# Last-quarter saves of the gates block split into smaller DMAs, and the mask load of the recurrence block moved to the scalar engine's queue

A Trainium2 kernel in raw Bass, reviewed for correctness before it was run.

## The reference

~~~python
import math
import jax, jax.numpy as jnp
from jax import lax
import numpy as np
D_MODEL = 1024
BATCH = 1
SEQ = 2048
DEPTH = 1
HEAD_DIM = 64
MIX_WIDTH = D_MODEL
RWKV_WIDTH = MIX_WIDTH // 2
ATTN_WIDTH = MIX_WIDTH - RWKV_WIDTH
RWKV_HEADS = RWKV_WIDTH // HEAD_DIM
ATTN_Q_HEADS = ATTN_WIDTH // HEAD_DIM
ATTN_KV_HEADS = 2
ATTN_GROUP = ATTN_Q_HEADS // ATTN_KV_HEADS
DECAY_LORA = 64
ICLR_LORA = 64
GATE_LORA = 128
N_DIRS = 2
WINDOW = 128
BLOCK = 128
REL_BUCKETS = 32
REL_MAX_DIST = 128
D_FF = ((8 * D_MODEL // 3 + 127) // 128) * 128
CONV_WIDTH = 3
NORM_EPS = 1e-6
LNX_EPS = 64e-5
RWKV_SPLITS = [RWKV_WIDTH, 2 * RWKV_WIDTH, 3 * RWKV_WIDTH,
               3 * RWKV_WIDTH + DECAY_LORA, 3 * RWKV_WIDTH + DECAY_LORA + ICLR_LORA]
RWKV_COLS = 3 * RWKV_WIDTH + DECAY_LORA + ICLR_LORA + GATE_LORA
KV_COLS = ATTN_KV_HEADS * HEAD_DIM
ATTN_COLS = ATTN_WIDTH + 2 * KV_COLS
N_IN = RWKV_COLS + ATTN_COLS
kernel_name = "hybrid_rwkv7_swa_convglu_encoder"
def rms_norm(x, g, eps=NORM_EPS):
    xf = x.astype(jnp.float32)
    y = xf * lax.rsqrt(jnp.mean(xf * xf, axis=-1, keepdims=True) + eps)
    return (y * g.astype(jnp.float32)).astype(x.dtype)
def t5_bucket(rel):
    nb = REL_BUCKETS // 2
    max_exact = nb // 2
    ret = jnp.where(rel > 0, nb, 0)
    n = jnp.abs(rel)
    large = max_exact + (jnp.log(jnp.maximum(n, 1).astype(jnp.float32) / max_exact)
                         / math.log(REL_MAX_DIST / max_exact) * (nb - max_exact)).astype(jnp.int32)
    large = jnp.minimum(large, nb - 1)
    return ret + jnp.where(n < max_exact, n, large)
def rwkv7_step(S, inp):
    r, w, k, v, a, b = inp
    sa = jnp.einsum('dbhvk,dbhk->dbhv', S, a)
    S = S * w[..., None, :] + sa[..., None] * b[..., None, :] + v[..., :, None] * k[..., None, :]
    y = jnp.einsum('dbhvk,dbhk->dbhv', S, r)
    return S, y
def rwkv7_bidir(p, mu_prev, mu_next, w0, w2, a0, a2, g2, k_k, k_a, r_k, lnx_w, lnx_b):
    B, T, _ = p.shape
    H, N, C = RWKV_HEADS, HEAD_DIM, RWKV_WIDTH
    pf = p.astype(jnp.float32)
    prev = jnp.pad(pf, ((0, 0), (1, 0), (0, 0)))[:, :-1]
    nxt = jnp.pad(pf, ((0, 0), (0, 1), (0, 0)))[:, 1:]
    pf = pf + mu_prev * (prev - pf) + mu_next * (nxt - pf)
    r, k, v, xw, xa, xg = jnp.split(pf, RWKV_SPLITS, axis=-1)
    w_raw = w0[:, None, None, :] + jnp.einsum('btr,drc->dbtc', jnp.tanh(xw), w2)
    decay = jnp.exp(-jnp.exp(-jax.nn.softplus(-w_raw) - 0.5))
    iclr = jax.nn.sigmoid(a0[:, None, None, :] + jnp.einsum('btr,drc->dbtc', xa, a2))
    gate = jax.nn.sigmoid(xg) @ g2
    heads = lambda t: t.reshape(t.shape[:-1] + (H, N))
    kk = heads(k * k_k)
    kk = kk * lax.rsqrt(jnp.sum(kk * kk, axis=-1, keepdims=True) + 1e-12)
    kd = k[None] * (1.0 + (iclr - 1.0) * k_a)
    b = heads(iclr) * kk[None]
    def dirs(t):
        t = jnp.stack([t[0], jnp.flip(t[1], axis=1)])
        return jnp.moveaxis(t, 2, 0)
    shared = lambda t: jnp.broadcast_to(t[None], (N_DIRS,) + t.shape)
    xs = (dirs(shared(heads(r))), dirs(heads(decay)), dirs(heads(kd)),
          dirs(shared(heads(v))), dirs(shared(-kk)), dirs(b))
    S0 = jnp.zeros((N_DIRS, B, H, N, N), jnp.float32)
    _, y = lax.scan(rwkv7_step, S0, xs)
    y = jnp.moveaxis(y, 0, 2)
    y = y[0] + jnp.flip(y[1], axis=1)
    mu = jnp.mean(y, axis=-1, keepdims=True)
    var = jnp.mean(jnp.square(y - mu), axis=-1, keepdims=True)
    y = ((y - mu) * lax.rsqrt(var + LNX_EPS)).reshape(B, T, C) * lnx_w + lnx_b
    bonus = jnp.sum(heads(r) * heads(kd[0] + kd[1]) * r_k, axis=-1, keepdims=True) * heads(v)
    return ((y + bonus.reshape(B, T, C)) * gate).astype(p.dtype)
def banded_attention(q, k, v, q_gain, k_gain, rel_bias, sink):
    B, T, _ = q.shape
    nb = T // BLOCK
    q = rms_norm(q.reshape(B, T, ATTN_Q_HEADS, HEAD_DIM), q_gain)
    k = rms_norm(k.reshape(B, T, ATTN_KV_HEADS, HEAD_DIM), k_gain)
    v = v.reshape(B, T, ATTN_KV_HEADS, HEAD_DIM)
    qb = q.reshape(B, nb, BLOCK, ATTN_KV_HEADS, ATTN_GROUP, HEAD_DIM)
    def windows(t):
        tp = jnp.pad(t, ((0, 0), (BLOCK, BLOCK), (0, 0), (0, 0)))
        tp = tp.reshape(B, nb + 2, BLOCK, ATTN_KV_HEADS, HEAD_DIM)
        return jnp.concatenate([tp[:, :-2], tp[:, 1:-1], tp[:, 2:]], axis=2)
    kw, vw = windows(k), windows(v)
    s = jnp.einsum('bnqhgd,bnkhd->bnhgqk', qb, kw).astype(jnp.float32) * (HEAD_DIM ** -0.5)
    q_off = jnp.arange(BLOCK)[:, None]
    k_off = jnp.arange(3 * BLOCK)[None, :] - BLOCK
    rel = k_off - q_off
    bias = rel_bias[t5_bucket(rel)].astype(jnp.float32)
    bias = jnp.transpose(bias, (2, 0, 1)).reshape(ATTN_KV_HEADS, ATTN_GROUP, BLOCK, 3 * BLOCK)
    k_pos = jnp.arange(nb)[:, None] * BLOCK + k_off
    valid = (jnp.abs(rel) <= WINDOW)[None] & ((k_pos >= 0) & (k_pos < T))[:, None, :]
    s = jnp.where(valid[None, :, None, None], s + bias, -jnp.inf)
    sink_l = sink.astype(jnp.float32).reshape(ATTN_KV_HEADS, ATTN_GROUP)[None, None, :, :, None, None]
    m = jnp.maximum(jnp.max(s, axis=-1, keepdims=True), sink_l)
    pr = jnp.exp(s - m)
    denom = jnp.sum(pr, axis=-1, keepdims=True) + jnp.exp(sink_l - m)
    o = jnp.einsum('bnhgqk,bnkhd->bnqhgd', (pr / denom).astype(v.dtype), vw)
    return o.reshape(B, T, ATTN_WIDTH)
def conv_glu(h, w_up, conv_w, conv_b, w_down):
    T = h.shape[1]
    u = h @ w_up
    pad = CONV_WIDTH // 2
    up = jnp.pad(u, ((0, 0), (pad, pad), (0, 0)))
    u = sum(up[:, i:i + T] * conv_w[i] for i in range(CONV_WIDTH)) + conv_b
    g, val = jnp.split(u, 2, axis=-1)
    return (jax.nn.silu(g) * val) @ w_down
def setup_inputs(seed: int = 0) -> dict:
    key = jax.random.key(seed)
    ks = jax.random.split(key, 26)
    L, C = DEPTH, RWKV_WIDTH
    nrm = lambda k, shape, s: jax.random.normal(k, shape, jnp.float32) * s
    return {
        "x": nrm(ks[0], (BATCH, SEQ, D_MODEL), 1.0),
        "g_mix": 1.0 + nrm(ks[1], (L, D_MODEL), 0.02),
        "w_in": nrm(ks[2], (L, D_MODEL, N_IN), D_MODEL ** -0.5),
        "mu_prev": jax.random.uniform(ks[3], (L, RWKV_COLS), jnp.float32, 0.0, 0.5),
        "mu_next": jax.random.uniform(ks[4], (L, RWKV_COLS), jnp.float32, 0.0, 0.5),
        "w0": jax.random.uniform(ks[5], (L, N_DIRS, C), jnp.float32, -6.5, -1.0),
        "w2": nrm(ks[6], (L, N_DIRS, DECAY_LORA, C), 0.1),
        "a0": nrm(ks[7], (L, N_DIRS, C), 0.3),
        "a2": nrm(ks[8], (L, N_DIRS, ICLR_LORA, C), 0.5 * ICLR_LORA ** -0.5),
        "g2": nrm(ks[9], (L, GATE_LORA, C), GATE_LORA ** -0.5),
        "k_k": 0.85 + nrm(ks[10], (L, C), 0.05),
        "k_a": 1.0 + nrm(ks[11], (L, C), 0.05),
        "r_k": nrm(ks[12], (L, RWKV_HEADS, HEAD_DIM), 0.1),
        "lnx_w": 1.0 + nrm(ks[13], (L, C), 0.02),
        "lnx_b": nrm(ks[14], (L, C), 0.01),
        "q_gain": 1.0 + nrm(ks[15], (L, HEAD_DIM), 0.02),
        "k_gain": 1.0 + nrm(ks[16], (L, HEAD_DIM), 0.02),
        "rel_bias": nrm(ks[17], (REL_BUCKETS, ATTN_Q_HEADS), 0.3),
        "sink": nrm(ks[18], (L, ATTN_Q_HEADS), 0.5),
        "w_out": nrm(ks[19], (L, MIX_WIDTH, D_MODEL), MIX_WIDTH ** -0.5),
        "g_ffn": 1.0 + nrm(ks[20], (L, D_MODEL), 0.02),
        "w_up": nrm(ks[21], (L, D_MODEL, 2 * D_FF), D_MODEL ** -0.5),
        "conv_w": nrm(ks[22], (L, CONV_WIDTH, 2 * D_FF), CONV_WIDTH ** -0.5),
        "conv_b": nrm(ks[23], (L, 2 * D_FF), 0.01),
        "w_down": nrm(ks[24], (L, D_FF, D_MODEL), D_FF ** -0.5),
    }
def reference(x, g_mix, w_in, mu_prev, mu_next, w0, w2, a0, a2, g2, k_k, k_a, r_k, lnx_w, lnx_b,
              q_gain, k_gain, rel_bias, sink, w_out, g_ffn, w_up, conv_w, conv_b, w_down):
    for l in range(DEPTH):
        h = rms_norm(x, g_mix[l])
        proj = h @ w_in[l]
        p_rwkv = proj[..., :RWKV_COLS]
        q = proj[..., RWKV_COLS:RWKV_COLS + ATTN_WIDTH]
        k = proj[..., RWKV_COLS + ATTN_WIDTH:RWKV_COLS + ATTN_WIDTH + KV_COLS]
        v = proj[..., RWKV_COLS + ATTN_WIDTH + KV_COLS:]
        y_rwkv = rwkv7_bidir(p_rwkv, mu_prev[l], mu_next[l], w0[l], w2[l], a0[l], a2[l], g2[l],
                             k_k[l], k_a[l], r_k[l], lnx_w[l], lnx_b[l])
        y_attn = banded_attention(q, k, v, q_gain[l], k_gain[l], rel_bias, sink[l])
        x = x + jnp.concatenate([y_rwkv, y_attn], axis=-1) @ w_out[l]
        x = x + conv_glu(rms_norm(x, g_ffn[l]), w_up[l], conv_w[l], conv_b[l], w_down[l])
    return x
_drawn_inputs = setup_inputs
def setup_inputs(seed=0):
    import zlib
    import numpy as np
    out = dict(_drawn_inputs(seed))
    spreads = {}
    factors = {'g_mix': 3.504,
     'w2': 4.276,
     'lnx_w': 28.062,
     'lnx_b': 60.821,
     'q_gain': 8.0,
     'k_gain': 8.0,
     'rel_bias': 7.87,
     'sink': 8.0,
     'g_ffn': 12.647,
     'conv_b': 24.917}
    for name, (base, spread) in spreads.items():
        noise = np.random.default_rng([zlib.crc32(name.encode()), seed]).standard_normal(out[name].shape)
        drawn = base * np.exp(spread * noise) if base else spread * noise
        out[name] = __import__('jax').numpy.asarray(drawn.astype(out[name].dtype))
    for name, factor in factors.items():
        out[name] = (out[name] * factor).astype(out[name].dtype)
    return out
~~~

## The kernel before

This version passed the check below.

Parts that the change does not touch are left out, as marked.

~~~python
from contextlib import ExitStack
import numpy as np
import concourse.bass as bass
from concourse import mybir
ALU = mybir.AluOpType
ACT = mybir.ActivationFunctionType
AX_X = mybir.AxisListType.X
F32 = mybir.dt.float32
F32R = mybir.dt.float32r
P = 128
T = 2048
DM = 1024
KD = DM // P
NT = 512
TN = T // NT
HD = 64
RW = 512
RU = RW // P
R_TILES = 14
AH = 8
L = 64
NCH = T // L
NB = T // P
FT = 22
EPS = 1e-6
LNX_EPS = 64e-5
KAPPA = float(np.exp(-0.5))
NEG = -1e30
CONST_COLS = dict(ident=128, heads_ones=128, all_ones=128)
MASK_COLS = dict(halves=2, both0=128, both1=128, running0=128, running1=128)
# ... lines 31 to 58 left out
def semaphores(nc, ctx, phase, names):
    return {n: ctx.enter_context(nc.semaphore(f"{phase}_{n}")) for n in names}
# ... lines 61 to 71 left out
STEP = 16
BIAS_COPIES = STEP + P // STEP - 1
# ... lines 74 to 84 left out
def first_block(nc, K):
    QK = AH // 2 + 1
    MT = QK + 1
    ITEMS = TN * MT
    AHEAD = (TN - 1) * MT + 1
    BIAS = {AHEAD: range(0, 2), AHEAD + 1: range(2, 5), AHEAD + 2: range(5, 8)}
    SCALE = {3: range(0, 2), 4: range(2, 5), 5: range(5, 8)}
    HIGH = {4: range(0, 4), 5: range(4, 8)}
    with ExitStack() as ctx:
        sb = lambda n, s, t=F32: ctx.enter_context(nc.sbuf_tensor("first_" + n, s, t))
        ps = lambda n, s: ctx.enter_context(nc.psum_tensor("first_" + n, s, F32))
        S = semaphores(nc, ctx, "first", [
# ... lines 97 to 130 left out
        with nc.Block() as block:
# ... lines 132 to 298 left out
            def _(pool):
# ... lines 300 to 310 left out
                def body(g, n, m):
                    if g + 1 < ITEMS:
                        split(g + 1)
                    if n + 1 < TN and m >= 3:
# ... lines 315 to 317 left out
            def _(dve):
# ... lines 319 to 321 left out
                def added(n, ks):
                    for k in ks:
                        if k == 0:
                            continue
                        done(dve, "x_squared", n * KD + k + 1)
                        if k == 1:
# ... lines 328 to 372 left out
def attention_block(nc, K):
    HH = AH // 2
    HW = HH // 2
    W = 3 * P
    ITEMS = NB * AH
    PB = 2 * HH
    GROUPS = ITEMS // HH
    SCALE, TURN, WEIGH = 5, 7, 9
    with ExitStack() as ctx:
        sb = lambda n, s: ctx.enter_context(nc.sbuf_tensor("attention_" + n, s, F32))
        ps = lambda n, s: ctx.enter_context(nc.psum_tensor("attention_" + n, s, F32))
        S = semaphores(nc, ctx, "attention", [
# ... lines 385 to 397 left out
        ident = K.const("ident")
        items = [(i, i // AH, i % AH // 2 + i % 2 * HH) for i in range(ITEMS)]
        def rows(j):
            return slice(HD * j, HD * j + HD)
# ... lines 402 to 416 left out
        def slots(eng, *stages):
            last = max(lag for lag, _ in stages)
            for i in range(ITEMS + last):
                for lag, stage in stages:
                    if 0 <= i - lag < ITEMS:
                        stage(*items[i - lag])
        with nc.Block() as block:
            @block.sync
            def _(sp):
# ... lines 426 to 428 left out
                for b in range(NB):
                    if b + 2 < NB:
                        load(b + 2)
                    if b == NB - 1:
                        done(sp, "biased", ITEMS)
                        sp.dma_start(K.rwkv_w[:, :, :], K.d["w_rwkv"][0]).then_inc(S["w_in"], 16)
                    for s in range(2):
# ... lines 436 to 491 left out
            def _(act):
# ... lines 493 to 512 left out
                def split(i, b, h):
                    if i == ITEMS - 1:
                        done(act, "w_in", 16)
                        nc.scalar.copy(K.rwkv_hi[:, :, :], K.rwkv_w[:, :, :]).then_inc(S["w_hi"], 1)
# ... lines 517 to 524 left out
            def _(dve):
# ... lines 526 to 555 left out
                def split(i, b, h):
                    if i == ITEMS - 1:
                        done(dve, "w_hi", 1)
                        nc.vector.tensor_tensor(K.rwkv_lo[:, :, :], K.rwkv_w[:, :, :], K.rwkv_hi[:, :, :].bitcast(F32),
# ... lines 560 to 562 left out
def rwkv_project_block(nc, K):
    RKV = 3 * RU
    with ExitStack() as ctx:
        sb = lambda n, s, t=F32: ctx.enter_context(nc.sbuf_tensor("rwkv_project_" + n, s, t))
        S = semaphores(nc, ctx, "rwkv_project", ["padded", "keep_a", "keep_set", "w_in", "w_hi", "w_lo"]
# ... lines 568 to 578 left out
        p_proj = ctx.enter_context(nc.psum_tensor("p_rwkv", [P, 2, TN, NT], F32))
# ... lines 580 to 695 left out
GATES = ("csum0", "b1_0", "kd_0", "kk", "csum1", "b1_1", "kd_1")
GATE = {n: slice(RU * j, RU * j + RU) for j, n in enumerate(GATES)}
def gates_block(nc, K):
    CN = NT // L
    TT = NT // P
    ITEMS = 2 * RU
    RAW_AT = {0: 1, ITEMS + 3: 2, 2 * ITEMS + 3: 3}
    ROOTS_AT = {4: 0, ITEMS + 2: 1, 2 * ITEMS - 1: 2, 3 * ITEMS - 1: 3}
    SUMS_AT = {5: 0, ITEMS + 2: 1, 2 * ITEMS - 1: 2, 3 * ITEMS - 1: 3}
    UNIT_AT = {6: 0, ITEMS + 2: 1, 2 * ITEMS - 1: 2, 3 * ITEMS - 1: 3}
    IRING = 9
    with ExitStack() as ctx:
        sb = lambda n, s: ctx.enter_context(nc.sbuf_tensor("gates_" + n, s, F32))
        ps = lambda n, s: ctx.enter_context(nc.psum_tensor("gates_" + n, s, F32))
        S = semaphores(nc, ctx, "gates", [
            "tok_lora", "iclr_lora", "ss", "csum", "sig", "iclr", "sq", "log", "inv", "row", "kk", "b1",
            "ones", "less", "csum_out", "keep", "kd", "kn", "w_in", "k_in0", "k_in1", "saved0", "saved1"])
        lora = K.lora
        tri = sb("tri", [P, 2, P])
        row = sb("row", [P, T])
        keys = sb("keys", [P, 2, CN, RU, L])
        out = sb("out", [P, 2, CN, len(GATES) * RU, L])
        kk = sb("kk", [P, RU, NT])
        inv = sb("inv", [P, RU, NT])
# ... lines 720 to 727 left out
        by_chunk = lambda ap: ap.rearrange("p (c t) -> p c t", t=L)
        group = lambda name: GATE[name].start
        items = [(n, i, i // RU, i % RU) for n in range(TN) for i in range(ITEMS)]
        def done(eng, name, n):
            if n > 0:
                eng.wait_ge(S[name], n)
        def out_free(eng, n):
            if n >= 2:
                eng.wait_ge(S[f"saved{n % 2}"], 16 * len(GATES) if n % 2 == 0 else 32)
        with nc.Block() as block:
            @block.sync
            def _(sp):
                src = K.rkv.rearrange("c p m t -> p c (m t)")
                dst = K.gates.rearrange("c p m t -> p c (m t)")
                def load(n):
                    sp.dma_start(keys[:, n % 2].rearrange("p c m t -> p c (m t)"),
                                 src[:, n * CN:(n + 1) * CN, RU * L:2 * RU * L]).then_inc(
                        S[f"k_in{n % 2}"], 16)
                load(0)
                load(1)
                for n in range(TN):
                    def save(first, last):
                        at = slice(group(first) * L, (group(last) + RU) * L)
                        sp.dma_start(dst[:, n * CN:(n + 1) * CN, at],
                                     out[:, n % 2, :, group(first):group(last) + RU].rearrange(
                                         "p c m t -> p c (m t)")).then_inc(S[f"saved{n % 2}"], 16)
                    if n == 0:
                        done(sp, "csum_out", RU)
                        save("csum0", "csum0")
                        done(sp, "kd", RU)
                        save("kd_0", "kd_0")
                        done(sp, "kn", 1)
                        save("kk", "kk")
                        done(sp, "csum_out", ITEMS)
                        save("csum1", "csum1")
                        done(sp, "kd", ITEMS)
                        save("kd_1", "kd_1")
                        done(sp, "kk", 1)
                        load(2)
                        done(sp, "b1", RU)
                        save("b1_0", "b1_0")
                        done(sp, "b1", ITEMS)
                        save("b1_1", "b1_1")
                        continue
                    done(sp, "csum_out", n * ITEMS + RU)
                    done(sp, "b1", n * ITEMS + RU)
                    done(sp, "kd", n * ITEMS + RU)
                    done(sp, "kn", n + 1)
                    save("csum0", "kk")
                    done(sp, "csum_out", (n + 1) * ITEMS)
                    done(sp, "b1", (n + 1) * ITEMS)
                    done(sp, "kd", (n + 1) * ITEMS)
                    if n + 2 < TN:
                        done(sp, "kk", n + 1)
                        load(n + 2)
                    save("csum1", "kd_1")
                sp.wait_ge(S["saved0"], 16 * (len(GATES) + 2))
                sp.wait_ge(S["saved1"], 64)
            @block.tensor
            def _(pe):
                def sums(n):
                    done(pe, "sq", n + 1)
                    for u in range(RU):
                        done(pe, "log", (n * RU + u) // 2)
                        pe.matmul(p_ss[:, u % 2], K.const("heads_ones"), inv[:, u], start=True,
                                  stop=True).then_inc(S["ss"], 1)
                def running(g, n, i, d, t):
                    done(pe, "sig", g + 1)
                    done(pe, "csum_out", g - 1)
                    for u in range(RU):
                        mm = pe.matmul(p_csum[:, g % 2, u], sig[:, g % 2, u * P:(u + 1) * P], tri[:, d],
                                       start=True, stop=True)
                    mm.then_inc(S["csum"], 1)
                for g, (n, i, d, j) in enumerate(items):
                    done(pe, "row", n + 1)
                    done(pe, "ones", min(n, 1) + 1)
                    done(pe, "sig", g - 1)
                    at = n * NT + j * P
                    pe.matmul(p_tok[:, g % 2], row[:, at:at + P], lora[:, d], start=True,
                              stop=True).then_inc(S["tok_lora"], 1)
                    done(pe, "iclr", g - 1)
                    pe.matmul(p_iclr[:, g % 2], lora[:, 2 + d, j * P:(j + 1) * P],
# ... lines 810 to 818 left out
            def _(act):
                at = columns_at(MASK_COLS)[0]["running0"][0]
                act.dma_start(tri[:, :, :].rearrange("p d t -> p (d t)"),
                              K.d["masks"][:, at:at + 2 * P]).then_inc(S["w_in"], 16)
                def roots(n):
                    for u in range(0, RU, 2):
# ... lines 825 to 830 left out
                for g, (n, i, d, j) in enumerate(items):
# ... lines 832 to 834 left out
                    done(act, "iclr_lora", g + 1)
                    done(act, "b1", g - IRING + 1)
                    done(act, "keep", g - IRING + 1)
                    nc.scalar.activation(iclr[:, g % IRING], p_iclr[:, g % 2], ACT.Sigmoid,
# ... lines 839 to 845 left out
            def _(pool):
                def raw(n):
                    pool.wait_ge(S[f"k_in{n % 2}"], 16 * (n // 2 + 1))
                    done(pool, "kn", n)
                    for u in range(RU):
                        op = nc.gpsimd.tensor_tensor(
                            by_chunk(kk[:, u]), keys[:, n % 2, :, u, :],
                            K.vec("k_k", u).unsqueeze(2).to_broadcast([P, CN, L]), ALU.mult)
                    op.then_inc(S["kk"], 1)
                    done(pool, "kk", n + 1)
                    nc.gpsimd.tensor_tensor(inv[:, :, :], kk[:, :, :], kk[:, :, :], ALU.mult).then_inc(S["sq"], 1)
                raw(0)
                for g, (n, i, d, u) in enumerate(items):
# ... lines 859 to 862 left out
                    out_free(pool, n)
                    nc.gpsimd.tensor_tensor(out[:, n % 2, :, group(f"b1_{d}") + u, :], by_chunk(iclr[:, g % IRING]),
                                            out[:, n % 2, :, group("kk") + u, :], ALU.mult).then_inc(S["b1"], 1)
            @block.vector
            def _(dve):
# ... lines 868 to 873 left out
                def unit(n):
                    out_free(dve, n)
                    for u in range(RU):
                        done(dve, "inv", (n * RU + u) // 2 + 1)
                        op = nc.vector.tensor_tensor(out[:, n % 2, :, group("kk") + u, :], by_chunk(kk[:, u]),
                                                     by_chunk(inv[:, u]), ALU.mult)
                    op.then_inc(S["kn"], 1)
                def times_k(g, n, i, d, u):
                    done(dve, "keep", g + 1)
                    nc.vector.tensor_tensor(out[:, n % 2, :, group(f"kd_{d}") + u, :],
                                            by_chunk(keep[:, g % 2]), keys[:, n % 2, :, u, :],
                                            ALU.mult).then_inc(S["kd"], 1)
                def sums_out(g, n, i, d, t):
                    done(dve, "csum", g + 1)
                    chunks = P // L
                    nc.vector.tensor_copy(
                        out[:, n % 2, t * chunks:(t + 1) * chunks, GATE[f"csum{d}"], :],
                        p_csum[:, g % 2].rearrange("p u (c t) -> p c u t", t=L)).then_inc(S["csum_out"], 1)
                dve.wait_ge(S["less"], 1)
                copy_row(0)
                for g, (n, i, d, u) in enumerate(items):
# ... lines 895 to 900 left out
                    done(dve, "iclr", g + 1)
                    done(dve, "kd", g - 1)
                    nc.vector.tensor_scalar(keep[:, g % 2], iclr[:, g % IRING], K.vec("k_a", u), less[:, u:u + 1],
                                            ALU.mult, ALU.add).then_inc(S["keep"], 1)
# ... lines 905 to 909 left out
def recurrence_block(nc, K):
    LAG = 8
    RING = LAG + 1
    GROUP = 4
    NG = NCH // GROUP
    BL = 32
    PARTS = (0.31, 0.62, 0.93, 1.0)
    SLOTS = range(-LAG - 1, NCH)
    live = lambda c: 0 <= c < NCH
    TURNS = 3
    turns = lambda c: range(max(0, (c + LAG) * TURNS), min(NCH // 2, (c + LAG + 1) * TURNS))
    with ExitStack() as ctx:
        def sb(n, *s):
            return [ctx.enter_context(nc.sbuf_tensor(f"rec_{n}{d}", [P, *s], F32)) for d in range(2)]
        def one(n, *s):
            return ctx.enter_context(nc.sbuf_tensor("rec_" + n, [P, *s], F32))
        S = {}
        for n in ("in_even", "in_odd", "v_even", "v_odd", "y_even", "y_odd", "raw_even", "raw_odd", "kept_even",
# ... lines 928 to 931 left out
            S[n] = [ctx.enter_context(nc.semaphore(f"rec_{n}{d}")) for d in range(2)]
        G = {n: ctx.enter_context(nc.semaphore("rec_" + n)) for n in
             ("init", "dec_set", "mask_in", "turned", "solved", "returned", "step", "eye_zero", "eye_set", "first_quarter_in")}
        INIT = 6 + 2 * 4
        inp = [K.inp[:, d] for d in range(2)]
# ... lines 937 to 950 left out
        H = sb("H", 2, RU, L)
        ys = sb("ys", 2, RU, L)
        Z = sb("Z", RU, L)
        side = sb("side", RU, L)
        low = sb("low", RU, L)
        E = one("E", 2 * GROUP * RU, BL)
        W = one("W", BL, BL)
        V = one("V", BL, BL)
        part = one("part", BL * BL // 4)
        upper = one("upper", 2 * GROUP * RU, BL)
        lower = one("lower", 2 * GROUP * RU, BL)
        mask_at, mask_cols = columns_at(MASK_COLS)
        masks = one("masks", mask_at["running0"][0])
        mask_of = lambda n: masks[:, mask_at[n][0]:mask_at[n][1]]
        bank = [[ctx.enter_context(nc.psum_tensor(f"rec_bank{j}{d}", [P, RU, P], F32)) for j in range(4)]
                for d in range(2)]
        over_units = lambda m: m.unsqueeze(1).to_broadcast([P, RU, m.shape[-1]])
        at_chunk = lambda c, d: c if d == 0 else NCH - 1 - c
        GROUPS = (("csum", "b1", "kd", "kk"), ("kk", "csum", "b1", "kd"))
        FIRST = (0, 3)
# ... lines 971 to 975 left out
        HALVES = [slice(0, 64), slice(64, 128)]
        DIRS = range(2)
        def done(eng, name, d, n):
            if n > 0:
                eng.wait_ge(S[name][d], n)
        def done_all(eng, name, n):
            if n > 0:
                eng.wait_ge(G[name], n)
        costs = [2 * (BL - 1 - b) * (b + 1) + 60 for b in range(BL - 1)]
        share = np.cumsum(costs) / sum(costs)
        def solve(eng, ops, g, i):
            if i == 0:
                done_all(eng, "returned", g)
                ops.memset(V[:, :, :], 0.0).then_inc(G["eye_zero"], 1)
                done_all(eng, "eye_zero", g + 1)
                ops.memset(V.rearrange("p a c -> p (a c)")[:, 0:BL * BL:BL + 1], 1.0).then_inc(
                    G["eye_set"], 1)
                done_all(eng, "eye_set", g + 1)
                done_all(eng, "turned", g + 1)
            before = PARTS[i - 1] if i else 0.0
            for b in range(BL - 1):
                if not before < share[b] <= PARTS[i] + 1e-9:
                    continue
                below, cols, n = slice(b + 1, BL), slice(0, b + 1), BL - 1 - b
                steps = 2 * (g * (BL - 1) + b)
                product = part[:, 0:n * (b + 1)].rearrange("p (a c) -> p a c", c=b + 1)
                done_all(eng, "step", steps)
                ops.tensor_tensor(product, W[:, below, b].unsqueeze(2).to_broadcast([P, n, b + 1]),
                   V[:, b, cols].unsqueeze(1).to_broadcast([P, n, b + 1]), ALU.mult).then_inc(
                    G["step"], 1)
                done_all(eng, "step", steps + 1)
                op = ops.tensor_tensor(V[:, below, cols], V[:, below, cols], product, ALU.add)
                op.then_inc(G["step"], 1)
        with nc.Block() as block:
            @block.sync
            def _(sp):
# ... lines 1012 to 1035 left out
                        for h in range(2):
                            sp.dma_start(stacked[d][HALVES[1 - h], c % 2, :, h], K.v_chunks[
                                at_chunk(c, d)][HALVES[h]].rearrange("p (m t) -> p m t", t=L)).then_inc(
                                S[parity("v", c)][d], 16)
                def store(c):
                    for d in DIRS:
                        done(sp, "y_copied", d, c + 1)
                        sp.dma_start(K.y_dirs[d, at_chunk(c, d)],
                                     ys[d][:, c % 2].rearrange("p m t -> p (m t)")).then_inc(
                            S[parity("y", c)][d], 16)
                def first_quarter():
                    chunks = slice(0, NCH // TN)
                    for j in range(2):
                        sp.dma_start(K.rv[:, j].rearrange("p c m t -> p c (m t)"),
                                     rkv_dram[:, chunks, 2 * j * RU * L:(2 * j + 1) * RU * L]).then_inc(
                            G["first_quarter_in"], 16)
                    for d in DIRS:
                        for name in ("ar", "b", "k", "dec", "grow"):
                            done(sp, name, d, NCH)
                        cols = GATE[f"kd_{d}"]
                        sp.dma_start(mix_keys(K, d).rearrange("p c m t -> p c (m t)"),
                                     gat_dram[:, chunks, cols.start * L:cols.stop * L]).then_inc(
                            G["first_quarter_in"], 16)
                load(0)
                sp.dma_start(masks[:, :], K.d["masks"][:, 0:mask_at["running0"][0]]).then_inc(G["mask_in"], 16)
                load(1)
                for r in range(2):
                    load_raw(r)
                for c in SLOTS:
                    if c + LAG + 2 >= 2 and live(c + LAG + 2):
                        load(c + LAG + 2)
                    for r in turns(c):
                        if r + 2 < NCH // 2:
                            load_raw(r + 2)
                    if c == -1:
                        for d in DIRS:
                            for n in ("kept_even", "kept_odd"):
                                sp.wait_ge(S[n][d], 16 * (NCH // 4))
                        load_v(0)
                        load_v(1)
                    if c >= 0 and live(c + 2):
                        load_v(c + 2)
                    if live(c):
                        store(c)
                    if c == NCH - 8:
                        first_quarter()
                for d in DIRS:
                    for n in ("y_even", "y_odd"):
                        sp.wait_ge(S[n][d], 16 * (NCH // 2))
# ... lines 1085 to 1185 left out
                    done(pe, "m_copied", d, m + 1)
                    if d == 0:
                        lhs, rhs = low[d], Z[d][:, :, BL:L]
                    else:
                        lhs, rhs = side[d], low[d][:, :, 0:BL]
                    each(bank[d][1][:, :, 0:BL], lhs, rhs).then_inc(S["corner"][d], 1)
                pe.wait_ge(G["init"], INIT)
                for c in SLOTS:
                    now, ahead, front = live(c), live(c + 1), live(c + LAG)
                    for go, stage, n in ((now, x_part, c), (ahead, ak_part, c + 1), (now, u_part, c),
                                         (ahead, rb_part, c + 1), (now and c < NCH - 1, h_part, c),
                                         (now, y_part, c), (ahead, tok_b_part, c + 1), (ahead, tok_part, c + 1),
                                         (ahead, cross, c + 1), (front, gram, c + LAG),
                                         (ahead, corner, c + 1)):
                        if go:
                            for d in DIRS:
                                stage(n, d)
                    for r in turns(c):
                        for d in DIRS:
                            v_part(r, d)
            @block.scalar
            def _(act):
                copy = nc.scalar.copy
                half = lambda j: mask_of("halves")[:, j:j + 1]
                act.wait_ge(G["mask_in"], 16)
                act.wait_ge(G["dec_set"], 2)
                def x_copy(c, d):
                    done(act, "x", d, c + 1)
                    copy(xs[d][:, :, :], bank[d][0][:, :, 0:L]).then_inc(S["x_copied"][d], 1)
                def u_copy(c, d):
                    done(act, "u", d, c + 1)
                    done(act, "y", d, c - 1)
                    copy(stacked[d][HALVES[0], c % 2, :, 0], bank[d][0][HALVES[0], :, 0:L])
                    copy(stacked[d][HALVES[1], c % 2, :, 1], bank[d][0][HALVES[1], :, 0:L]).then_inc(
                        S["u_copied"][d], 1)
                def decay(f, d):
                    done(act, parity("in", f), d, 32 * (f // 2 + 1))
                    done(act, "ar", d, f)
                    nc.scalar.activation(dec[d][:, :, 1:L + 1], given(d, f, "csum"), ACT.Exp,
                                         scale=-KAPPA).then_inc(S["dec"][d], 1)
                def growth(f, d):
                    done(act, "b", d, f)
                    done(act, "k", d, f)
                    nc.scalar.activation(grow[d][:, :, :], given(d, f, "csum"), ACT.Exp,
                                         scale=KAPPA).then_inc(S["grow"][d], 1)
                def tok_copy(c, d):
                    done(act, "tok", d, c + 1)
                    done(act, "h", d, c)
                    copy(toks[d][:, :, :, :], bank[d][3].rearrange("p u (j t) -> p u j t", j=2)).then_inc(
                        S["tok_copied"][d], 1)
                def spread(m, d):
                    done_all(act, "returned", m // GROUP + 1)
                    done(act, "u", d, m)
                    own, other = (upper, lower) if d == 0 else (lower, upper)
                    at = problems(m, d)
                    for j in range(2):
                        nc.scalar.activation(Z[d][:, :, j * BL:(j + 1) * BL], own[:, at], ACT.Copy,
                                             scale=half(j))
                    nc.scalar.activation(side[d][:, :, d * BL:(d + 1) * BL], other[:, at], ACT.Copy,
                                         scale=half(d)).then_inc(S["spread"][d], 1)
                def y_copy(c, d):
                    done(act, "y", d, c + 1)
                    done(act, parity("y", c), d, 16 * (c // 2))
                    copy(ys[d][:, c % 2], bank[d][1][:, :, 0:L]).then_inc(S["y_copied"][d], 1)
                def v_copy(r, d):
                    done(act, "v", d, r + 1)
                    done(act, parity("kept", r), d, 16 * (r // 2))
                    copy(vtok[d][:, r % 2], bank[d][3 - r % 2 * 3][:, :, 0:L]).then_inc(S["v_copied"][d], 1)
                    done(act, "v_copied", d, r + 1)
                    act.dma_start(K.v_chunks[at_chunk(r, d)],
                                  vtok[d][:, r % 2].rearrange("p m t -> p (m t)")).then_inc(
                        S[parity("kept", r)][d], 16)
                def cross_copy(m, d):
                    done(act, "cross", d, m + 1)
                    done(act, "corner", d, m)
                    copy(low[d][:, :, 0:BL], bank[d][1][:, :, 0:BL]).then_inc(S["m_copied"][d], 1)
# ... lines 1262 to 1280 left out
            def _(pool):
                tt = nc.gpsimd.tensor_tensor
                def keys(f, d):
                    done(pool, "grow", d, f + 1)
                    done(pool, "y", d, f - RING + 1)
                    tt(bt[d][:, f % RING], given(d, f, "b1"), grow[d][:, :, :], ALU.mult).then_inc(S["b"][d], 1)
                    tt(kt[d][:, f % RING], given(d, f, "kd"), grow[d][:, :, :], ALU.mult).then_inc(S["k"][d], 1)
                for d in DIRS:
                    nc.gpsimd.memset(ring_g[d][:, :, :, 0:BL], 0.0).then_inc(G["init"], 1)
# ... lines 1290 to 1299 left out
            def _(dve):
                tt = nc.vector.tensor_tensor
                half = lambda j: mask_of("halves")[:, j:j + 1]
                STEPS = 2 * (BL - 1)
                for d in DIRS:
                    nc.vector.memset(dec[d][:, :, 0:L + 2:L + 1], 1.0).then_inc(G["dec_set"], 1)
                for d in DIRS:
                    for j in (2, 3, 0, 1):
                        nc.vector.memset(bank[d][j][:, :, :], 0.0).then_inc(G["init"], 1)
                dve.wait_ge(G["mask_in"], 16)
                def scaled(f, d):
                    done(dve, "dec", d, f + 1)
# ... lines 1312 to 1348 left out
                def diagonal_a(f, d):
                    done(dve, "gram", d, f + 1)
                    done_all(dve, "turned", f // GROUP)
                    nc.vector.tensor_scalar(E[:, problems(f, d)], bank[d][2][:, :, 0:BL], half(0), None,
                                            ALU.mult).then_inc(S["diag_a"][d], 1)
# ... lines 1354 to 1359 left out
                def turn(g):
                    for d in DIRS:
                        done(dve, "diag_b", d, (g + 1) * GROUP)
                    done_all(dve, "step", g * STEPS)
                    nc.vector.transpose(W[:, :, :], E.rearrange("p q j -> p j q")).then_inc(G["turned"], 1)
                def turn_back(g):
                    done_all(dve, "step", (g + 1) * STEPS)
                    for d in DIRS:
                        done(dve, "spread", d, g * GROUP)
# ... lines 1369 to 1402 left out
def mix_block(nc, K):
    CN = NT // L
    EARLY = 6
    LATE = 2
    SLOTS = TN * KD
    with ExitStack() as ctx:
        sb = lambda n, s, t=F32: ctx.enter_context(nc.sbuf_tensor("mix_" + n, s, t))
        ps = lambda n, s: ctx.enter_context(nc.psum_tensor("mix_" + n, s, F32))
        S = semaphores(nc, ctx, "mix", [
            "g2_in", "w_in0", "w_in1", "w_hi", "w_lo", "y_in", "k_in", "v_in", "a_in", "x_in0", "x_in1", "x_in2",
            "saved0", "saved1", "saved2", "both", "key0", "mean", "centred", "squared", "key1",
            "square_mean", "dot", "gate", "log", "inv", "norm0", "bonus", "with_bonus", "gated", "hi", "lo",
            "used", "summed", "added", "x_squared", "gathered", "total", "total_root", "total_inv",
# ... lines 1416 to 1428 left out
        attn = sb("attn", [P, RU, NT])
        y = sb("y", [P, 2, CN, RU, L])
        key, rv = [mix_keys(K, d) for d in range(2)], K.rv
        p_out = ps("p_out", [P, 3, NT])
# ... lines 1433 to 1436 left out
        ORDER = list(range(RU, KD)) + list(range(RU))
# ... lines 1438 to 1441 left out
        AHEAD = (TN - 1) * KD + 1
        HALF = KD // 2
# ... lines 1444 to 1448 left out
        LATEST = SLOTS - 2
# ... lines 1450 to 1461 left out
        with nc.Block() as block:
            @block.sync
            def _(sp):
# ... lines 1465 to 1467 left out
                def load_quarter(n):
                    at = slice(n * CN, (n + 1) * CN)
                    rkv = K.rkv.rearrange("c p m t -> p c (m t)")
                    gat = K.gates.rearrange("c p m t -> p c (m t)")
# ... lines 1472 to 1487 left out
                def load_x(s):
                    b = s % 3
                    if s >= 3:
                        sp.wait_ge(S[f"saved{b}"], 16 * (s // 3))
                        sp.wait_ge(S["x_squared"], s - 2)
                    sp.dma_start(xt[:, b], K.d["xT"][:, s % KD, toks(s // KD)]).then_inc(S[f"x_in{b}"], 16)
# ... lines 1494 to 1506 left out
                for s in range(SLOTS):
# ... lines 1508 to 1519 left out
                    done(sp, "added", s + 1)
                    sp.dma_start(K.x2_dram[m][:, toks(n)], xt[:, s % 3]).then_inc(S[f"saved{s % 3}"], 16)
                    if s + 3 < SLOTS:
                        load_x(s + 3)
                for b in range(3):
                    sp.wait_ge(S[f"saved{b}"], 16 * len(range(b, SLOTS, 3)))
            @block.tensor
            def _(pe):
# ... lines 1528 to 1782 left out
UP_PARTS = range(1, 8)
UP_X, UP_Y, UP_Z = (0, 5), (2, 6), 4
def up_operand(K, i):
    return K.a_hi[i], K.a_lo[i], K.b_hi[i], K.b_lo[i]
def up_block(nc, K):
    G = 2 * FT
    HALF = KD // 2
    with ExitStack() as ctx:
        S = semaphores(nc, ctx, "up", [f"p{i}" for i in UP_PARTS] + [f"a_hi{i}" for i in UP_PARTS]
# ... lines 1792 to 1799 left out
        A = {"11": a_raw[:, 0, 0:HALF], "12": a_raw[:, 0, HALF:], "21": a_raw[:, 1, 0:HALF],
# ... lines 1801 to 1812 left out
        LAST = FT - 1
# ... lines 1814 to 1825 left out
        with nc.Block() as block:
            @block.sync
            def _(sp):
# ... lines 1829 to 1857 left out
                for g in range(-1, G + 1):
# ... lines 1859 to 1867 left out
                    if g == 1:
                        load_second()
                sp.wait_ge(S["saved"], 16 * G)
            @block.tensor
            def _(pe):
# ... lines 1873 to 2196 left out
def down_block(nc, K):
    HK = FT // 2
    HM = KD // 2
    ORDER = (1, 2, 7, 6, 5, 3, 4)
    PASS = len(ORDER) * HK
    STEPS = 2 * PASS
    KEEP = 4
    RING = HK - KEEP
    LAG, LAG4 = 2, 5
    with ExitStack() as ctx:
        sb = lambda n, s, t=F32: ctx.enter_context(nc.sbuf_tensor("down_" + n, s, t))
        S = semaphores(nc, ctx, "down", [f"in{i}_{k}" for i in (1, 2, 7, 6) for k in range(HK)]
# ... lines 2209 to 2217 left out
        p_x, p_y = (ctx.enter_context(nc.psum_tensor("down_p_" + n, [P, HM, NT], F32)) for n in "xy")
# ... lines 2219 to 2234 left out
        with nc.Block() as block:
            @block.sync
            def _(sp):
# ... lines 2238 to 2248 left out
                def load_two(n):
                    done(sp, "t2_sum", n * HK + KEEP)
                    sp.dma_start(two[:, 0:KEEP], x2_dram[:, HM:2 * HM, toks(n, 0)]).then_inc(S["xb_in"], 16)
                def store(name, n, col, half, of, saved):
                    for m in range(HM):
                        done(sp, name, HM * n + m + 1)
                        sp.dma_start(K.out[col * HM + m][:, toks(n, half)], of[:, m]).then_inc(S[saved], 16)
                def one_saved(count):
                    sp.wait_ge(S["saved_a"], 16 * HM * count)
# ... lines 2258 to 2455 left out
VECS = dict(eps=1, g_mix=KD, g_ffn=KD, mu_prev=R_TILES, mu_next=R_TILES, q_gain=1, k_gain=1, k_k=RU, k_a=RU,
            r_k=RU, lnx_w=RU, lnx_b=RU, w0=2 * RU, a0=2 * RU, sink=AH, tiny=1, ln_eps=1,
            conv_w=3 * 2 * FT, conv_b=2 * FT)
def build(nc, d, out):
    K = Kit()
# ... lines 2461 to 2466 left out
    K.bias_rows = nc.dram_tensor("bias_rows", [AH, BIAS_COPIES, 512], F32, kind=d["_scratch"]).ap()
    K.rkv = nc.dram_tensor("rkv_chunks", [NCH, P, 3 * RU, L], F32, kind=d["_scratch"]).ap()
    K.gates = nc.dram_tensor("gate_chunks", [NCH, P, len(GATES) * RU, L], F32, kind=d["_scratch"]).ap()
    K.q_dram = nc.dram_tensor("q_dram", [P, AH // 2, T], F32, kind=d["_scratch"]).ap()
    K.v_chunks = nc.dram_tensor("v_chunks", [NCH, P, RU * L], F32, kind=d["_scratch"]).ap()
    K.attn_out = nc.dram_tensor("attn_out", [P, RU, T], F32, kind=d["_scratch"]).ap()
    K.y_dirs = nc.dram_tensor("y_dirs", [2, NCH, P, RU * L], F32, kind=d["_scratch"]).ap()
    K.x2_dram = nc.dram_tensor("x2_dram", [KD, P, T], F32, kind=d["_scratch"]).ap()
    K.act_out = nc.dram_tensor("act_out", [FT, P, T], F32, kind=d["_scratch"]).ap()
    with ExitStack() as ctx:
        K.early = ExitStack()
        K.vecs = ctx.enter_context(nc.sbuf_tensor("vecs_sb", [P, nvec], F32))
        K.consts = K.early.enter_context(nc.sbuf_tensor("consts_sb", [P, ncst], F32))
# ... lines 2480 to 2483 left out
def phases(nc, K):
    hold = lambda n, s, t=F32, side="left": nc.sbuf_tensor(n, s, t, side=side)
# ... lines 2486 to 2527 left out
    with ExitStack() as up:
# ... lines 2529 to 2538 left out
        K.up_p = up.enter_context(nc.psum_tensor("up_p", [P, 8, NT], F32))
# ... lines 2540 to 2543 left out
def kernel(**inputs):
# ... lines 2545 to 2589 left out
    for name, a in laid.items():
        a = _np.ascontiguousarray(a)
        arrays[f"in_{name}"] = a
        d[name] = nc.dram_tensor(f"in_{name}", a.shape, _mybir.dt.from_np(a.dtype), kind="ExternalInput").ap()
    out = nc.dram_tensor("out_dram", (KD, 128, T), _mybir.dt.float32, kind="ExternalOutput").ap()
# ... lines 2595 to 2598 left out
~~~

## The change

The gates block ends by waiting for the whole second direction of the last quarter before it stores it. The change stores that part in pieces of two units, each as soon as its producers have counted far enough, so that less DMA time is left at the end of the phase. In the recurrence block the mask load moves from the sync queue to the scalar queue, so that the chunk loads start sooner. The scalar engine then waits for the masks only in `spread`, where it first uses them.

~~~diff
--- before.py
+++ after.py
@@ -773,17 +773,26 @@
                     done(sp, "b1", n * ITEMS + RU)
                     done(sp, "kd", n * ITEMS + RU)
                     done(sp, "kn", n + 1)
                     save("csum0", "kk")
+                    if n == TN - 1:
+                        for u in range(0, RU, 2):
+                            for name, ready in (("csum1", "csum_out"), ("kd_1", "kd"), ("b1_1", "b1")):
+                                done(sp, ready, n * ITEMS + RU + u + 2)
+                                at = group(name) + u
+                                sp.dma_start(dst[:, n * CN:(n + 1) * CN, at * L:(at + 2) * L],
+                                             out[:, n % 2, :, at:at + 2].rearrange("p c m t -> p c (m t)")).then_inc(
+                                    S[f"saved{n % 2}"], 16)
+                        continue
                     done(sp, "csum_out", (n + 1) * ITEMS)
                     done(sp, "b1", (n + 1) * ITEMS)
                     done(sp, "kd", (n + 1) * ITEMS)
                     if n + 2 < TN:
                         done(sp, "kk", n + 1)
                         load(n + 2)
                     save("csum1", "kd_1")
                 sp.wait_ge(S["saved0"], 16 * (len(GATES) + 2))
-                sp.wait_ge(S["saved1"], 64)
+                sp.wait_ge(S["saved1"], 32 + 16 * (1 + 3 * RU // 2))
             @block.tensor
             def _(pe):
                 def sums(n):
                     done(pe, "sq", n + 1)
@@ -1056,9 +1065,8 @@
                         sp.dma_start(mix_keys(K, d).rearrange("p c m t -> p c (m t)"),
                                      gat_dram[:, chunks, cols.start * L:cols.stop * L]).then_inc(
                             G["first_quarter_in"], 16)
                 load(0)
-                sp.dma_start(masks[:, :], K.d["masks"][:, 0:mask_at["running0"][0]]).then_inc(G["mask_in"], 16)
                 load(1)
                 for r in range(2):
                     load_raw(r)
                 for c in SLOTS:
@@ -1206,9 +1214,9 @@
             @block.scalar
             def _(act):
                 copy = nc.scalar.copy
                 half = lambda j: mask_of("halves")[:, j:j + 1]
-                act.wait_ge(G["mask_in"], 16)
+                act.dma_start(masks[:, :], K.d["masks"][:, 0:mask_at["running0"][0]]).then_inc(G["mask_in"], 16)
                 act.wait_ge(G["dec_set"], 2)
                 def x_copy(c, d):
                     done(act, "x", d, c + 1)
                     copy(xs[d][:, :, :], bank[d][0][:, :, 0:L]).then_inc(S["x_copied"][d], 1)
@@ -1233,8 +1241,9 @@
                     done(act, "h", d, c)
                     copy(toks[d][:, :, :, :], bank[d][3].rearrange("p u (j t) -> p u j t", j=2)).then_inc(
                         S["tok_copied"][d], 1)
                 def spread(m, d):
+                    done_all(act, "mask_in", 16)
                     done_all(act, "returned", m // GROUP + 1)
                     done(act, "u", d, m)
                     own, other = (upper, lower) if d == 0 else (lower, upper)
                     at = problems(m, d)
~~~

## The check

The check is the build for the chip, then a run in the instruction-level simulator with its race detector on. The run must end, and the outputs must be finite and agree with the reference within bounds. The ways it can end:

A. it passes
B. a data race: two accesses to the same memory (SBUF, PSUM or DRAM) that nothing orders, a PSUM bank conflict among them
C. a semaphore race: a wait that different increments can meet, or an increment or clear that is not ordered with a wait and can change what the wait sees
D. deadlock or hang: instructions wait on each other for ever, whether the build finds the cycle, the simulator stops, or the run times out
E. NaN or inf turns up in an output or on the way
F. wrong values: finite, but they differ from the reference by more than the check allows
G. a read of memory that was never written or still holds another tile's data, or an access out of bounds
H. the build refuses the kernel: no space, an operand or instruction that the hardware rules do not allow, or a check of the builder such as low-precision accumulation
I. the chip stops the program with an error

## The review, before the run

**Counts on `saved1`.** Quarter n = 1 adds two saves, which is 32. Quarter n = 3 adds `save("csum0", "kk")` and then 2 × 3 small saves, 7 × 16 = 112. The total is 144, and `32 + 16 * (1 + 3 * RU // 2)` is 32 + 16 × 7 = 144.

`out_free` for n = 3 waits for 32. The n = 3 saves cannot feed that wait, because the first of them follows `done(sp, "kn", n + 1)`, and `unit(3)` calls `out_free` before it counts. `saved0` is untouched: 7 + 2 saves. The new `continue` also skips a load, whose guard `n + 2 < TN` is false for n = 3.

**Shapes.** `at = group(name) + u` covers two units of one group. The source `[P, 8, 2, 64]` flattens to `[P, 8, 128]`, and the destination columns `at * L:(at + 2) * L` match. The six pieces cover csum1, b1_1 and kd_1 exactly once.

**Who writes each piece.** The items are `(n, i, i // RU, i % RU)`, and the fourth field does not mean the same thing to every stage.

- `times_k(g, n, i, d, u)` and the Pool loop take it as a unit. They write `group(f"kd_{d}") + u` and `group(f"b1_{d}") + u` over all eight chunks. After RU + u + 2 items of the quarter, units u and u + 1 of direction 1 are complete, so the waits for kd_1 and b1_1 are right.
- `sums_out(g, n, i, d, t)` takes it as a token tile. It writes `out[:, n % 2, t * chunks:(t + 1) * chunks, GATE[f"csum{d}"], :]`, which is all four units of two chunks. The tensor engine agrees: `at = n * NT + j * P` selects 128 tokens, and `running` loops over the units inside one item.

**The csum1 piece for u = 0.** The wait is `n * ITEMS + RU + u + 2` = 24 + 4 + 0 + 2 = 30. That covers g = 28 and 29, token tiles 0 and 1, chunks 0 to 3. The DMA reads units 0 and 1 of all eight chunks. Chunks 4 to 7 are written by `sums_out` at g = 30 and g = 31, which make `csum_out` 31 and 32.

Nothing else orders those two copies. Earlier waits on sync reach only `csum_out` 28, `b1` 28, `kd` 28 and `kn` 4. The `kd` and `b1` waits at 30 come after, or belong to the later pieces. On the vector side `sums_out` waits only for `csum`, never for this save.

So the DMA reads bytes of `out[:, 1]` that VectorE is about to write or is writing. A DMA's wait happens on the issuing sequencer before dispatch (the Trainium skill, "DMA: Bandwidth & Descriptors"), so nothing later holds the read back. The old code waited for `(n + 1) * ITEMS` = 32 before any csum1 byte left. The u = 2 piece waits for 32 and is safe.

If the race went unreported, csum1 units 0 and 1 in the last four chunks could carry quarter 1's sums, and the backward recurrence would give wrong values. The slot was written in quarter 1, so this is not an unwritten read. VectorE runs its items in order, and Pool's `b1` does not depend on `csum_out` 31 or 32. The earlier waits therefore do not hide the overlap.

**Masks.** There is one `mask_in` increment, now issued on the scalar queue. VectorE still has `dve.wait_ge(G["mask_in"], 16)`. In the scalar code shown, masks are read only through `half`, used in `spread`, which now begins with `done_all(act, "mask_in", 16)`. The DMA is issued before any wait of that engine, so no cycle forms. The `masks` tile has no other writer shown. Safe.

**Numerics, PSUM, space.** No arithmetic, bank or allocation changes.

Least trusted place: `("csum1", "csum_out")` in the new loop, which counts token tiles as if they were units.

Chances: A 3%, B 88%, C 1%, D 1%, E 1%, F 5%, G 1%, H 0%, I 0%.

Forecast: B

## The result

The version failed with a data race.

~~~text
RaceCondition: Single-core race (core 0)
WRITE(gates_out) without proper synchronization with prior op READ(gates_out) that updates gates_saved1 to 64, but this WRITE only waited on gates_saved1 >= 32 since its last clear or decrement (4 increments before that are not counted). The prior op is SDMA packets on HWDGE queue of SP (qSPDynamicHW) engines 0,1,2,3,4,5,6,7,8,9,10,11,12,13,14,15 (#296 on engine 0).
Prior Instruction I-5887 :  SP DMACopy wait:S[gates_csum_out]>=30 out=[dt.float32@gate_chunks_set+5506048:[[1792, 128], [229376, 8], [1, 128]]] in=[dt.float32@gates_out_set+15360:[[28672, 128], [1792, 8], [1, 128]]] queue=qSPDynamicHW mode=Copy oob_is_err=True cce_op=AluOpType.bypass single_packet=False ant_dge_precooked=True  update:S[gates_saved1]+=16
Current Instruction I-6969 : DVE TensorCopy wait:S[gates_csum]>=31 out=[dt.float32@gates_out_set+22528:[[28672, 128], [1792, 2], [1, 256]]] in=[dt.float32@gates_p_csum_set:[[1024, 128], [64, 2], [128, 4], [1, 64]]]  update:S[gates_csum_out]++1
~~~

## The repair

A later version passed the same check. Against the failing version:

~~~diff
--- before.py
+++ after.py
@@ -770,19 +770,25 @@
                         save("b1_1", "b1_1")
                         continue
                     done(sp, "csum_out", n * ITEMS + RU)
                     done(sp, "b1", n * ITEMS + RU)
                     done(sp, "kd", n * ITEMS + RU)
                     done(sp, "kn", n + 1)
                     save("csum0", "kk")
                     if n == TN - 1:
                         for u in range(0, RU, 2):
-                            for name, ready in (("csum1", "csum_out"), ("kd_1", "kd"), ("b1_1", "b1")):
+                            done(sp, "csum_out", n * ITEMS + RU + u + 2)
+                            part = slice(u * CN // RU, (u + 2) * CN // RU)
+                            cols = slice(group("csum1") * L, (group("csum1") + RU) * L)
+                            sp.dma_start(dst[:, n * CN + part.start:n * CN + part.stop, cols],
+                                         out[:, n % 2, part, group("csum1"):group("csum1") + RU].rearrange(
+                                             "p c m t -> p c (m t)")).then_inc(S[f"saved{n % 2}"], 16)
+                            for name, ready in (("kd_1", "kd"), ("b1_1", "b1")):
                                 done(sp, ready, n * ITEMS + RU + u + 2)
                                 at = group(name) + u
                                 sp.dma_start(dst[:, n * CN:(n + 1) * CN, at * L:(at + 2) * L],
                                              out[:, n % 2, :, at:at + 2].rearrange("p c m t -> p c (m t)")).then_inc(
                                     S[f"saved{n % 2}"], 16)
                         continue
                     done(sp, "csum_out", (n + 1) * ITEMS)
                     done(sp, "b1", (n + 1) * ITEMS)
                     done(sp, "kd", (n + 1) * ITEMS)
~~~

## Why

**Fault.** The new loop stores csum1 by pairs of units, and the wait in front of it counts something else. These lines give csum1 the same rule as kd_1 and b1_1:

`for name, ready in (("csum1", "csum_out"), ("kd_1", "kd"), ("b1_1", "b1")):`
`done(sp, ready, n * ITEMS + RU + u + 2)`

For kd and b1 an item is one unit, written over all eight chunks. For csum an item is one tile of 128 tokens. `sums_out` writes `t * chunks:(t + 1) * chunks`, two chunks, in all four units of `GATE[f"csum{d}"]`. Two items of csum therefore finish chunks 0 to 3 of every unit. They do not finish units 0 and 1 in every chunk.

**Matching the message.** Per partition, one half of `out` is 8 × 28 × 64 = 14336 elements.

- The read starts at 15360 = 14336 + 16 × 64. That is half 1, group 16, the start of csum1. Its shape is 8 chunks of 128 elements, units 0 and 1. The wait `gates_csum_out]>=30` equals 24 + 4 + 0 + 2, so this is the u = 0 piece with n = 3.
- The write starts at 22528 = 14336 + 4 × 1792 + 1024. That is half 1, chunk 4, group 16, over 2 chunks and 256 elements. It waits for `gates_csum` 31 = g + 1, so g = 30, direction 1, token tile 2.

The two overlap in units 0 and 1 of chunks 4 and 5. The read needs only `csum_out` 30, and this write is what raises it to 31.

`saved1` stands at 32 after quarter 1 and at 48 after `save("csum0", "kk")`, and the csum1 piece brings it to 64. VectorE had waited only for 32, which is the `out_free` value. Nothing orders the pair. The copy at g = 31, chunks 6 and 7, stands the same way by the code, although the message names one pair, the one with g = 30.

**Repair.** The csum1 store leaves the shared loop. `part` is chunks 0 to 3 for u = 0 and 4 to 7 for u = 2, and `cols` takes all four units. The waits stay at 30 and 32, and now they name exactly the items that wrote those chunks.

This cures the fault, because each byte is stored after its own producer, and the later copies touch other bytes. The number of stores is still six, so the final wait of 144 needs no change. The kd_1 and b1_1 lines keep their rule, and the shorter tuple only takes csum1 out. The mask lines of the recurrence block are untouched by the repair and stood in the version that passed.

Making VectorE wait for the csum1 store to complete before the copies at g = 30 and g = 31 would answer the message's wording, but the store would then be expected to send the slot's old contents in chunks 4 to 7 (not run).

**Not settled.** No values of the failing version are shown, so how far the output would have moved is unknown.

## On a chip

Yes, by the code: the store may fetch units 0 and 1 of csum1 in chunks 4 to 7 before VectorE has written them, so the sums left from quarter 1, or a mixture, could go to `gate_chunks` and on to the recurrence. The Trainium skill, in "DMA: Bandwidth & Descriptors", says DMA engines do not wait on semaphores once a transfer is dispatched, so only timing would protect it. No chip run is shown.

## The review in hindsight

The review was right. The deciding step was to ask what the fourth field of `items` means to each stage, and to find that `sums_out(g, n, i, d, t)` takes it as a token tile while `times_k` takes it as a unit. It then put numbers on the first csum1 piece: a wait of 30, a read of eight chunks, and writes still to come at g = 30 and g = 31. The tool's offsets give the same piece and the copy at g = 30.

It described the hazard as a read of bytes not yet renewed. The tool reports the same pair as a write that did not wait for an earlier read.

One small statement went further than the printed code: "Pool's `b1` does not depend on `csum_out`". Part of that Pool loop is left out, and so are the lines of VectorE's loop that place `times_k` and `sums_out`. The `kd` and `b1` waits for 30 come after the csum1 store of the same trip and could not protect it. The waits for 28 come before it, so the forecast took on trust that those counts do not imply `csum_out` 32. The tool's report bears this out for the copy that raises the count to 31.

## What to carry to other kernels

When one large store is cut into pieces, work out for each piece which slice one increment of its semaphore stands for, and cut the store along that same axis. Groups that share a loop index and a count can still be produced along different axes, here units for one and token tiles for another. When a checker reports a write that did not wait for an earlier read, ask first whether the read was meant to come after that write. If it was, the reader's wait or its slice is what needs changing.
